# A change to a kernel

A Trainium2 kernel in Tile. Each change is traced through the code before it is run; then its result is given, and at the end why.

## The inputs

From the reference program:

~~~python
D_MODEL = 1024
BATCH = 1
SEQ = 256
DEPTH = 2
HEAD_DIM = 64
NSA_HEADS = 8
NSA_GROUPS = 2
CMP_BLOCK = 32
CMP_STRIDE = 16
CMP_HIDDEN = 256
SEL_BLOCK = 64
SEL_TOPK = 8
NSA_WINDOW = 512
SWA_HEADS = 8
SWA_GROUPS = 2
SWA_WINDOW = 128
FOX_HEADS = 8
FOX_GATE_BIAS = 3.0
Q_BLOCK = 128
REL_BUCKETS = 32
REL_MAX_DIST = 128
D_FF = 2816
N_BRANCH = 3
LN_EPS = 1e-5
DN_ALPHA = (2 * DEPTH) ** 0.25
DN_BETA = (8 * DEPTH) ** -0.25
W_A = NSA_HEADS * HEAD_DIM
KV_A = NSA_GROUPS * HEAD_DIM
W_B = SWA_HEADS * HEAD_DIM
KV_B = SWA_GROUPS * HEAD_DIM
W_C = FOX_HEADS * HEAD_DIM
D_IN = W_A + 6 * KV_A + 3 * NSA_HEADS + W_B + 2 * KV_B + 3 * W_C + FOX_HEADS
N_MIXERS = 2
SSD_D_INNER = 2 * D_MODEL
SSD_HEAD_DIM = 64
SSD_N_HEADS = SSD_D_INNER // SSD_HEAD_DIM
SSD_N_GROUPS = 4
SSD_HEADS_PER_GROUP = SSD_N_HEADS // SSD_N_GROUPS
SSD_D_STATE = 128
SSD_D_CONV = 4
SSD_CHUNK = 128
SSD_CONV_DIM = SSD_D_INNER + 2 * SSD_N_GROUPS * SSD_D_STATE
ATT_HEAD_DIM = 64
ROPE_THETA = 500000.0
def setup_inputs(seed=0):
    out = dict(first_inputs(seed))
    for name, value in second_inputs(seed + 1).items():
        if name != "x":
            out[name + "_2"] = value
    return out
def setup_inputs(seed=0):
    import zlib
    import numpy as np
    out = dict(_drawn_inputs(seed))
    spreads = {}
    factors = {'cmp_pe_k': 28.302,
     'cmp_pe_v': 5.167,
     'swa_sinks': 7.675,
     'fox_b_f': 39.64,
     'b_gate': 51.826,
     'ssd_conv_b_2': 3.151,
     'ssd_d_2': 30.103,
     'ssd_norm_w_2': 5.033,
     'moe_b_router_group_2': 18.366,
     'moe_b_router_expert_2': 6.492}
    for name, (base, spread) in spreads.items():
        noise = np.random.default_rng([zlib.crc32(name.encode()), seed]).standard_normal(out[name].shape)
        drawn = base * np.exp(spread * noise) if base else spread * noise
        out[name] = jnp.asarray(drawn.astype(out[name].dtype))
    for name, factor in factors.items():
        out[name] = (out[name] * factor).astype(out[name].dtype)
    return out
~~~

## The kernel

This version passes the check below. Parts that the changes do not touch are left out, as marked.

~~~python
import math
from contextlib import ExitStack, contextmanager
import numpy as np
import concourse.bass as bass
import concourse.tile as tile
from concourse import mybir
from concourse._compat import with_exitstack
F32 = mybir.dt.float32
F32R = mybir.dt.float32r
I32 = mybir.dt.int32
AF = mybir.ActivationFunctionType
ALU = mybir.AluOpType
AX = mybir.AxisListType
PSUM = bass.MemoryType.PSUM
D = 1024
# ... lines 16 to 22 stand in the diff
TAIL = 4
MTAIL = 4
SC2 = 2
DTAIL = 2
W2 = 4
F = 2816
DEPTH = 2
ALPHA = float((2 * DEPTH) ** 0.25)
LN_EPS = 1e-5
RMS_EPS = 1e-5
NEG = -1e30
TWO_PI = (6.28125, 0.0019350051879882812, 3.0199159819e-07)
PI_DOWN = 3.1415925
@with_exitstack
def tile_stack(ctx: ExitStack, tc: tile.TileContext, a: dict, out: bass.AP):
    nc = tc.nc
    def pool(name, bufs, space=bass.MemoryType.SB, side=None):
        return tc.tile_pool(name=name, bufs=bufs, space=space, side=side, reuse_waits="tile")
    const = ctx.enter_context(pool(name="const", bufs=1))
    wraw = ctx.enter_context(pool(name="wraw", bufs=NRAW))
    whl = ctx.enter_context(pool(name="whl", bufs=NSPLIT))
    xp = ctx.enter_context(pool(name="xp", bufs=1))
    def raw_tile(shape, name="w"):
        return wraw.tile(shape, F32, tag="w", name=name)
    behind = {}
    order = mybir.DependencyInfo(mybir.DependencyClass.NoSync, mybir.DependencyReason.DATA)
    def split_tile(shape):
        t = whl.tile([128, 2] + list(shape[1:]), F32R, tag="w8", name="whl")
        return t[:, 0], t[:, 1]
    def follow(x, *before):
        for y in before:
            if y is not None:
# ... lines 55 to 65 left out
    def split(w, shape):
        hi, lo = split_tile(shape)
        after_norm(nc.scalar.activation(out=hi, in_=w, func=AF.Copy),
                   nc.vector.tensor_tensor(out=lo, in0=w, in1=hi.bitcast(F32), op=ALU.subtract))
        return hi, lo
    def xh(c, t=None):
        return X["h"][:, :, c, :] if t is None else X["h"][:, t, c, :]
    def xl(c, t=None):
        return X["l"][:, :, c, :] if t is None else X["l"][:, t, c, :]
    def acc_half(accs, t, wh, wl, mh, ml, first, last):
        for hf in range(2):
            hs = slice(hf * 512, (hf + 1) * 512)
            mm3(accs[t][hf], mh[:, t * 128:(t + 1) * 128], ml[:, t * 128:(t + 1) * 128], wh[:, hs], wl[:, hs], first=first, last=last, skip=True)
    def acc_second(accs, c, n, wh, wl, mh, ml):
        for t in range(2):
            acc_half(accs, t, wh, wl, mh, ml, first=(c == 0), last=(c == n - 1))
    def acc_tiles(p, name, tags=None):
        return [[p.tile([128, 512], F32, tag=(tags or name) + str(2 * t + hf), name=f"{name}{2 * t + hf}") for hf in range(2)] for t in range(2)]
    def tail_half(accs, ks):
        def f(t):
            ts = slice(t * 128, (t + 1) * 128)
            for hf in range(2):
                hs = slice(hf * 512, (hf + 1) * 512)
                for n, (wh, wl, mh, ml) in enumerate(ks):
                    mm3(accs[t][hf], mh[:, ts], ml[:, ts], wh[:, hs], wl[:, hs], first=False, last=(n == len(ks) - 1), skip=True)
        return f
    def project_group(tiles, ws):
        for c in range(KC):
            for i, (wh, wl, n) in enumerate(ws):
                mm3(tiles[i // 2][0:n, i % 2, :], wh[:, c], wl[:, c], xh(c), xl(c),
                    first=(c == 0 and i % 2 == 0), last=(c == KC - 1), skip=True)
        return [tiles[i // 2][:, i % 2, :] for i in range(len(ws))]
    def load_cols(src, c0, n=256):
        t = raw_tile([128, KC, n])
        behind["load"] = nc.sync.dma_start(out=t, in_=src[:, c0:c0 + n].rearrange("(c p) m -> p c m", p=128))
        return t
    def load_rows(src, r0, n=2):
        t = raw_tile([128, n, D])
        nc.sync.dma_start(out=t, in_=src[r0 * 128:(r0 + n) * 128, :].rearrange("(c p) m -> p c m", p=128))
        return t
    def mm3(o, wh, wl, xh, xl, first, last, skip=False):
        nc.tensor.matmul(out=o, lhsT=wh, rhs=xh, start=first, stop=False, skip_group_check=skip)
        nc.tensor.matmul(out=o, lhsT=wh, rhs=xl, start=False, stop=False, skip_group_check=skip)
        return nc.tensor.matmul(out=o, lhsT=wl, rhs=xh, start=False, stop=last, skip_group_check=skip)
# ... lines 110 to 112 left out
    nc.vector.memset(ones, 1.0 / D)
# ... lines 114 to 121 left out
    def load_params(pp, pq):
        rows = []
        for name, pat in prow:
            ap = a[name].rearrange(pat, p=128)
            rows.append((name, ap, ap.shape[0]))
        base = 0
        stage = []
        for i in range(2):
            t = pp.tile([128, 128], F32, tag="prow", name=f"prow{i}")
            nc.vector.memset(t, 0.0)
            stage.append(t)
# ... lines 133 to 151 left out
    X = {}
    def x_tile(key, shape=(128, 2, KC, 128), dtype=F32R):
        return xp.tile(list(shape), dtype, tag="x" + key, name="x" + key)
    X["k"] = xp.tile([128, 2, D], F32, tag="xk", name="xk")
    def new_x():
        X["h"], X["l"] = x_tile("h"), x_tile("l")
    def turn_x(trp, t, hf, src, tag):
        ps = trp.tile([128, 4, 128], F32, tag=tag, name="xps")
        for c in range(4):
            nc.tensor.transpose(ps[:, c, :], src[:, c * 128:(c + 1) * 128], ident)
        cs = slice(hf * 4, hf * 4 + 4)
        return (nc.scalar.activation(out=X["h"][:, t, cs, :], in_=ps, func=AF.Copy),
                nc.vector.tensor_tensor(out=X["l"][:, t, cs, :], in0=ps, in1=X["h"][:, t, cs, :].bitcast(F32), op=ALU.subtract))
    last_tanh = []
    def tanh(out, in_, **kw):
        last_tanh[:-3] = []
        last_tanh.append(nc.scalar.activation(out=out, in_=in_, func=AF.Tanh, **kw))
# ... lines 169 to 172 left out
    def warm(out, n, after):
        for _ in range(n):
            x = nc.tensor.matmul(out=out, lhsT=ones, rhs=ones.unsqueeze(1).to_broadcast([128, 2, 128]), start=True, stop=True,
                                 skip_group_check=True)
            tc.add_manual_dep(x.ins, after.ins.name, order, reason="clock")
    def spread(ap):
        return ap.unsqueeze(0).to_broadcast([128, ap.shape[0]])
    def by_rows(ap):
        return ap.rearrange("p (k f) -> p f k", k=4)
    def finish(accs, last, scale, g, b, trp, tag="tr", room=None, dealt=False, was_dealt=False, write=None, loaded=False, before=(None, None)):
        behind["act0"], behind["dve0"] = before
        with pool(name="lnt", bufs=2) as tmp, ExitStack() as own:
            if room is not None:
                room = own.enter_context(pool(name="lnr", bufs=1, side=room))
                gb = room.tile([128, 2, D], F32, name="gb")
                r = room.tile([128, 2, D], F32, name="lnx")
            else:
                gb = raw_tile([128, 2, D], "gb")
                r = X["k"]
            for i, p in enumerate((g, b)):
# ... lines 193 to 197 left out
            if write is None:
# ... lines 199 to 207 left out
            def summed(t, hf):
                hs = slice(hf * 512, (hf + 1) * 512)
                k, z = X["k"][:, t, hs], r[:, t, hs]
                if was_dealt:
                    dve(V.scalar_tensor_tensor(out=flat(z), in0=by_rows(k), scalar=ALPHA * scale, in1=flat(accs[t][hf]), op0=ALU.mult, op1=ALU.add))
                else:
                    dve(V.scalar_tensor_tensor(out=z, in0=k, scalar=ALPHA * scale, in1=accs[t][hf], op0=ALU.mult, op1=ALU.add))
                dve(V.bn_stats(out=sm[t][0][:, hf * 6:hf * 6 + 6], in_=z))
            def centred(t):
# ... lines 217 to 223 left out
                for hf in range(2):
                    hs = slice(hf * 512, (hf + 1) * 512)
                    dve(V.scalar_tensor_tensor(out=r[:, t, hs], in0=r[:, t, hs], scalar=mv[:, 0:1], in1=gb[:, 0, hs], op0=ALU.subtract, op1=ALU.mult))
# ... lines 227 to 229 left out
            def scaled(t, hf):
                hs = slice(hf * 512, (hf + 1) * 512)
                y, bias, rs = r[:, t, hs], gb[:, 1, hs], sm[t][2]
                k = y if write is not None else X["k"][:, t, hs]
# ... lines 234 to 237 left out
                if write is not None:
# ... lines 239 to 246 left out
            if write is None:
# ... lines 248 to 252 left out
            if write is None:
# ... lines 254 to 262 left out
    def ffn(w1, w2, g, b, setup=None):
        NG = F // 256
        with pool(name="accps", bufs=1, space=PSUM) as aps, pool(name="gups", bufs=1, space=PSUM) as gps, \
                pool(name="trps", bufs=2, space=PSUM) as trp, pool(name="ffnt", bufs=2) as tmp:
            if setup is not None:
                setup = setup(trp)
            raw, hs, marked = {}, {}, []
            def load(G):
                for q in range(2):
                    t = raw_tile([128, 4, 2, 256])
                    for i in range(2):
                        c0 = i * F + G * 256
                        nc.sync.dma_start(out=t[:, :, i, :], in_=w1[q * 512:(q + 1) * 512, c0:c0 + 256].rearrange("(c p) m -> p c m", p=128))
                    raw[G, q] = t
                raw[G, 2] = load_rows(w2, 2 * G)
            def gate_up(G):
# ... lines 279 to 282 left out
                ws = []
                for k in range(0, KC, 2):
                    w = raw[G, k // 4][:, k % 4:k % 4 + 2].rearrange("p c i m -> p c (i m)")
                    hi, lo = split(w, [128, 2, 512])
                    ws += [(hi[:, i, :], lo[:, i, :]) for i in range(2)]
                turns = [(k, t) for t in range(2) for k in range(KC)] if G == 0 else [(k, t) for k in range(KC) for t in range(2)]
                for k, t in turns:
                    mm3(gu[:, t, :], xh(k, t), xl(k, t), *ws[k], first=(k == 0), last=(k == KC - 1), skip=True)
# ... lines 291 to 297 left out
            def turned(G, e):
                ps = trp.tile([128, 2, S], F32, tag="tr", name="hT")
# ... lines 300 to 303 left out
                hl = tmp.tile([128, 2, S], F32R, tag="hlo", name="hlo", bufs=3)
# ... lines 305 to 308 left out
            def down(G):
                hh, hl = hs.pop(G)
                return [split(raw[G, 2][:, j, :], [128, D]) + (hh[:, j, :], hl[:, j, :]) for j in range(2)]
            load(0)
            for G in range(NG):
# ... lines 314 to 324 left out
                if G == 1:
                    two = [aps.tile([128, 2, 512], F32, tag=f"acc{t}", name=f"acc{t}") for t in range(2)]
                    accs = [[a_[:, hf, :] for hf in range(2)] for a_ in two]
# ... lines 328 to 369 left out
    def setup_mix(pp, pq):
# ... lines 371 to 397 left out
        ps = pq.tile([16, TW], F32, tag="tr", name="ptr")
# ... lines 399 to 405 left out
        ts = [bias_tile(pp, h, nc.gpsimd, 8) for h in range(8)]
# ... lines 407 to 411 left out
    def token_mix(l):
        w_in, w_gate, w_out = a["w_in"][l], a["w_gate"][l], a["w_out"][l]
        with ExitStack() as st:
# ... lines 415 to 420 left out
            pop = st2.enter_context(pool(name="pop", bufs=2, space=PSUM))
            def load(src, c0, n=256):
                t = raw_tile([128, KC, n])
                nc.sync.dma_start(out=t, in_=src[:, c0:c0 + n].rearrange("(c p) m -> p c m", p=128))
                return t
# ... lines 426 to 468 left out
            def branch_gate(r):
                gt = ap_.tile([128, 2, D], F32, tag="gt", name="gt", bufs=1)
                for hf in range(2):
# ... lines 472 to 474 left out
                    ws = []
# ... lines 476 to 489 left out
            def branch_out(r, w, pair, oh, ol, gt, done=None):
                for q in range(2):
                    t = raw_tile([128, 4, 512])
                    cs = slice(q * 512, q * 512 + 512)
# ... lines 494 to 498 left out
                    ws = []
# ... lines 500 to 503 left out
                    for i in range(2):
                        ts = slice(i * 128, (i + 1) * 128)
# ... lines 506 to 515 left out
            gt = branch_gate(0)
            t = load(w_in, 512)
            ws = []
# ... lines 519 to 523 left out
            for n, ps in enumerate(project_group([pps.tile([128, 2, S], F32, tag="pp", name="pp") for _ in range(2)], ws)):
# ... lines 525 to 531 left out
            def compress_load(i, nm):
                w1 = a[f"cmp_{nm}_w1"][l].rearrange("(h i d) m -> h d i m", h=2, d=64)
                ts = []
# ... lines 535 to 542 left out
            def compress(i, ts):
                hp4 = scp.tile([128, 256], F32, tag="sc", name="hid4")
                for k in range(16):
                    o = k % 4 * 32
                    nc.tensor.matmul(out=hp4[o:o + 32], lhsT=blk[:, i, k, :], rhs=ts[k // 8][:, k % 8, :], start=(k < 4), stop=(k >= 12),
                                     skip_group_check=True, tile_position=(0, o))
# ... lines 549 to 562 left out
                hT = wk.tile([128, 2, 2, 4, 32], F32, tag="hidT", name="hidT", bufs=1)
# ... lines 564 to 568 left out
            ts, w2 = compress_load(0, "k")
            hT = compress(0, ts)
# ... lines 571 to 589 left out
            ts, w2 = compress_load(1, "v")
            hT = compress(1, ts)
# ... lines 592 to 623 left out
                s = wk.tile([128, 2, 4, 32], F32, tag="cs", name="cs", bufs=1)
# ... lines 625 to 719 left out
            gt = branch_gate(1)
# ... lines 721 to 753 left out
            gt = branch_gate(2)
# ... lines 755 to 757 left out
            accs = acc_tiles(acp, "macc")
            mh = [ap_.tile([128, 4, S], F32R, tag=k, name="mh", bufs=n) for k, n in (("q", 2), ("ka", 1))]
            ml = [ap_.tile([128, 4, S], F32R, tag=k, name="ml", bufs=n) for k, n in (("q", 2), ("kb", 1))]
            def done(q, t):
# ... lines 762 to 764 left out
                ts = slice(t * 128, (t + 1) * 128)
# ... lines 766 to 777 left out
    DI, HS, GS = 2048, 32, 4
# ... lines 779 to 795 left out
        ps = pp.tile([128, S], F32, tag="pp", name="pp")
# ... lines 797 to 808 left out
    def ssd(g, b):
        w_in, w_out = a["ssd_w_in_2"][0], a["ssd_w_out_2"][0]
        with ExitStack() as st:
# ... lines 812 to 832 left out
            ts = [load_cols(w_in, DI + 2048 + i * 256) for i in range(2)]
            early = [acp.tile([128, 2, S], F32, tag=f"sacc{i}", name="early") for i in range(2)]
            for c, ps in enumerate(project_group(early, [cols(t, k * 128) for t in ts for k in range(2)])):
                conv(ps, 16 + c, bc[:, 0, c, :])
            t = raw_tile([128, KC, 32])
# ... lines 838 to 850 left out
            nc.vector.tensor_tensor(out=da, in0=dt, in1=arow.unsqueeze(1).to_broadcast([128, 2, HS]), op=ALU.mult)
# ... lines 852 to 855 left out
            nc.tensor.matmul(out=ps, lhsT=da[:, 0, :], rhs=tri, start=True, stop=False, skip_group_check=True)
            nc.tensor.matmul(out=ps[:, 128:256], lhsT=da[:, 1, :], rhs=tri[:, 0:128], start=False, stop=True, skip_group_check=True)
# ... lines 858 to 860 left out
            cs = big.tile([128, 2, HS], F32, name="cs")
# ... lines 862 to 865 left out
            nc.vector.tensor_copy(out=cs, in_=ps)
# ... lines 867 to 881 left out
            def mix(j, xs, csb, y):
                e = wk.tile([128, 2, 384], F32, tag="e", name="e")
                for k in range(2):
                    h = 2 * j + k
                    nc.scalar.activation(out=e[:, k, 0:256], in_=csb[:, h % 4, :], func=AF.Relu, bias=cs[:, 0, h:h + 1], scale=-1.0)
                    nc.scalar.activation(out=e[:, k, 256:384], in_=csb[:, h % 4, 128:256], func=AF.Relu, bias=cs[:, 1, h:h + 1], scale=-1.0)
                nc.scalar.activation(out=e, in_=e, func=AF.Exp, scale=-1.0)
                nc.vector.tensor_tensor(out=e, in0=e, in1=cbm[:, j // 4, :].unsqueeze(1).to_broadcast([128, 2, 384]), op=ALU.mult)
# ... lines 890 to 893 left out
                nc.vector.tensor_tensor(out=xr, in0=pt.rearrange("p i (h d) -> p i h d", h=2),
                                        in1=dth[:, :, 2 * j:2 * j + 2].unsqueeze(3).to_broadcast([128, 2, 2, 64]), op=ALU.mult)
                yp = yps.tile([128, S], F32, tag="y", name="yp")
                for part in range(2):
                    for k in range(2):
                        o = yp[k * 64:k * 64 + 64]
                        if part == 0:
                            nc.tensor.matmul(out=o, lhsT=xr[:, 0, k, :], rhs=e[:, k, 0:256], start=True, stop=False, skip_group_check=True)
                        else:
                            nc.tensor.matmul(out=o[:, 128:256], lhsT=xr[:, 1, k, :], rhs=e[:, k, 256:384], start=False, stop=True,
                                             skip_group_check=True)
                nc.vector.scalar_tensor_tensor(out=y, in0=xs, scalar=dcol[:, j:j + 1], in1=yp, op0=ALU.mult, op1=ALU.add)
            accs = acc_tiles(acp, "sacc")
            parts = {}
            rows = {}
            def normed(k, y):
# ... lines 910 to 914 left out
                ms = late.tile([128, S], F32, tag="ms", name="ms", bufs=1)
                nc.vector.tensor_scalar(out=ms, in0=ps, scalar1=2.0, scalar2=None, op0=ALU.mult)
                rs = rsqrt_tile(late, ms, eps_r)
                for j in range(4):
                    nc.vector.scalar_tensor_tensor(out=y[:, j, :], in0=y[:, j, :], scalar=col("ssd_norm_w_2", 4 * k + j), in1=rs,
                                                   op0=ALU.mult, op1=ALU.mult)
                    yh = late.tile([128, S], F32R, tag="yh", name="yh", bufs=5 + TAIL)
                    yl = late.tile([128, S], F32R, tag="yl", name="yl", bufs=5 + TAIL)
                    nc.scalar.activation(out=yh, in_=y[:, j, :], func=AF.Copy)
                    nc.vector.tensor_tensor(out=yl, in0=y[:, j, :], in1=yh.bitcast(F32), op=ALU.subtract)
                    parts[4 * k + j] = (yh, yl)
            def out_w(j):
                if j % 2 == 0:
                    rows[0] = load_rows(w_out, j)
                return split(rows[0][:, j % 2, :], [128, D]) + parts.pop(j)
            for k in range(GS):
                y = late.tile([128, 4, S], F32, tag="yg", name="yg")
                for i in range(2):
                    csb = wk.tile([128, 4, S], F32, tag="csb", name="csb")
                    p = 2 * k + i
                    nc.scalar.dma_start(out=csb, in_=csd[4 * p:4 * p + 4, :].unsqueeze(0).to_broadcast([128, 4, S]))
                    tx = load_cols(w_in, DI + p * 256)
                    if p == 4:
                        behind["early"] = behind["load"]
                    tz = load_cols(w_in, p * 256)
                    for c in range(2):
# ... lines 941 to 950 left out
                        if 0 < k < 3:
                            acc_second(accs, j - 4, 16, *out_w(j - 4))
# ... lines 953 to 955 left out
            for j in range(8, 16 - TAIL):
                acc_second(accs, j, 16, *out_w(j))
# ... lines 958 to 961 left out
            finish(accs, tail_half(accs, tail), 1.0, g, b, trp, room="left", dealt=True, loaded=True)
    def dilated(g_, b_):
        wq, wo = a["attn_w_qkv_2"][0], a["attn_w_o_2"][0]
        with ExitStack() as st:
# ... lines 966 to 974 left out
            pop = st2.enter_context(pool(name="pop", bufs=1, space=PSUM))
# ... lines 976 to 982 left out
            nc.scalar.dma_start(out=pi, in_=a["positions_2"].to_broadcast([128, S]))
# ... lines 984 to 988 left out
            nc.vector.tensor_scalar(out=kk, in0=kk, scalar1=12582912.0, scalar2=None, op0=ALU.subtract)
# ... lines 990 to 1004 left out
            def load128(c0):
                t = raw_tile([128, KC, 128])
                behind["load"] = nc.sync.dma_start(out=t, in_=wq[:, c0:c0 + 128].rearrange("(c p) m -> p c m", p=128))
                return t
            def rope(ps, scale, dst=None, kz=None):
                f = wk.tile([128, S], F32, tag="rf", name="rf")
                nc.scalar.activation(out=f, in_=ps, func=AF.Copy, scale=scale)
# ... lines 1012 to 1016 left out
                if dst is not None:
                    nc.vector.tensor_tensor(out=dst, in0=f, in1=t, op=ALU.add)
                else:
                    for k in range(2):
                        pr = slice(k * 64, k * 64 + 64)
                        nc.vector.tensor_tensor(out=kz[pr, k, :], in0=f[pr], in1=t[pr], op=ALU.add)
            kzs = []
            for i in range(6):
# ... lines 1025 to 1027 left out
                kzs.append(kz)
            def heads(j):
                qs, ks, vs = [], [], []
                for p in range(3):
                    c0 = p * 1536 + j * 128
                    if j == 2 and p == 0:
                        behind["early"] = behind["load"]
# ... lines 1035 to 1040 left out
                    nc.scalar.activation(out=f, in_=ps, func=AF.Copy)
# ... lines 1042 to 1046 left out
                    qs.append(q)
                    ks.append(kz)
                    vs.append(v)
                return qs, ks, vs
            def attention(j, qs, ks, vs, scp, ptp, pop):
                pts = []
                for k in range(2):
                    m = wk.tile([128, 16], F32, tag="m", name="m")
                    ss = []
                    for p in range(3):
# ... lines 1057 to 1060 left out
                        for i, (sl, bs) in enumerate(((slice(0, 128), masks[:, p, 128:256]), (slice(128, 384), masks[:, p, :]))):
# ... lines 1062 to 1064 left out
                        ss.append(s)
                    for p in range(3):
                        for i, sl in enumerate((slice(0, 128), slice(128, 384))):
# ... lines 1068 to 1073 left out
                    for p in range(3):
                        for i, sl in enumerate((slice(0, 128), slice(128, 384))):
# ... lines 1076 to 1080 left out
                        nc.scalar.activation(out=pT, in_=pt, func=AF.Copy)
                        js.append(pT)
                    pts.append(js)
                po = pop.tile([128, S], F32, tag="po", name="po")
                for p in range(3):
                    for part in range(2):
                        for k in range(2):
                            o = po[k * 64:k * 64 + 64]
                            v = vs[p][:, part, k * 64:k * 64 + 64]
                            if part == 0:
                                nc.tensor.matmul(out=o, lhsT=v, rhs=pts[k][p][:, 0:256], start=(p == 0), stop=False, skip_group_check=True)
                            else:
                                nc.tensor.matmul(out=o[:, 128:256], lhsT=v, rhs=pts[k][p][:, 256:384], start=False, stop=(p == 2),
                                                 skip_group_check=True)
                nc.scalar.activation(out=oh[:, j, :], in_=po, func=AF.Copy)
                nc.vector.tensor_tensor(out=ol[:, j, :], in0=po, in1=oh[:, j, :].bitcast(F32), op=ALU.subtract)
            for j in range(3):
                attention(j, *heads(j), scp, ptp, pop)
# ... lines 1099 to 1101 left out
            acp = st.enter_context(pool(name="dacc", bufs=1, space=PSUM))
            accs = acc_tiles(acp, "dacc")
            with pool(name="scp2", bufs=SC2, space=PSUM) as scp, pool(name="ptp2", bufs=3 - SC2, space=PSUM) as ptp, \
                    pool(name="pop2", bufs=1, space=PSUM) as pop:
                rows = {}
                def out_w(j):
                    if j % 2 == 0:
                        rows[0] = load_rows(wo, j)
                    return split(rows[0][:, j % 2, :], [128, D]) + (oh[:, j, :], ol[:, j, :])
                attention(3, *parts, scp, ptp, pop)
                for j in range(4 - DTAIL):
                    acc_second(accs, j, 4, *out_w(j))
                ops = [out_w(j) for j in range(4 - DTAIL, 4)]
            st3.close()
# ... lines 1116 to 1122 stand in the diff
    rb = const.tile([128, DEPTH, 36], F32, name="rb")
    def setup_moe():
        nc.gpsimd.dma_start(out=iota, in_=a["c_iota"])
        for l in range(DEPTH):
            for h in range(2):
                nc.gpsimd.dma_start(out=rw[:, l, h * 4:h * 4 + 4, 0:4], in_=a["moe_w_router_group_2"][l][h * 512:(h + 1) * 512, :].rearrange("(p k) m -> p k m", k=4))
                nc.gpsimd.dma_start(out=rw[:, l, h * 4:h * 4 + 4, 4:36], in_=a["moe_w_router_expert_2"][l][h * 512:(h + 1) * 512, :].rearrange("(p k) m -> p k m", k=4))
            nc.gpsimd.dma_start(out=rb[:, l, 0:4], in_=spread(a["moe_b_router_group_2"][l]))
            nc.gpsimd.dma_start(out=rb[:, l, 4:36], in_=spread(a["moe_b_router_expert_2"][l]))
        yield
    def router_parts(rp, l):
        rs = rp.tile([128, KC, 72], F32R, name="rs")
        follow(nc.scalar.activation(out=rs[:, :, 0:36], in_=rw[:, l], func=AF.Copy), behind["act"])
        follow(nc.vector.tensor_tensor(out=rs[:, :, 36:72], in0=rw[:, l], in1=rs[:, :, 0:36].bitcast(F32), op=ALU.subtract), behind["dve"])
        return rs
    def moe(l, g_, b_, rs, write=False):
        w_g, w_u, w_d = a["moe_w_gate_2"][l], a["moe_w_up_2"][l], a["moe_w_down_2"][l]
        with ExitStack() as st:
            acp = st.enter_context(pool(name="eacc", bufs=1, space=PSUM))
            accs = acc_tiles(acp, "eacc")
# ... lines 1143 to 1145 left out
            mp = st3.enter_context(pool(name="em", bufs=2, space=PSUM))
            st4 = st.enter_context(ExitStack())
            ahead = [st4.enter_context(pool(name=f"ahead{i}", bufs=1)) for i in range(AHEAD)]
            gup = st4.enter_context(pool(name="egu", bufs=1, space=PSUM))
            def T(shape, name, dtype=F32):
                return rt.tile(shape, dtype, name=name)
            turn = [-1]
            slots = [(s[0], int(s[1:] or 0)) for s in ORDER[l].split()]
            pt = mp.tile([128, 2, 72], F32, tag="m", name="lgp")
            for t in range(2):
                for c in range(KC):
                    nc.tensor.matmul(out=pt[:, t, :], lhsT=xh(c, t), rhs=rs[:, c, :], start=(c == 0 and t == 0), stop=False, skip_group_check=True)
                    nc.tensor.matmul(out=pt[:, t, 0:36], lhsT=xl(c, t), rhs=rs[:, c, 0:36], start=False, stop=(c == KC - 1 and t == 1), skip_group_check=True)
# ... lines 1159 to 1161 left out
            nc.vector.tensor_tensor(out=lo, in0=pt[:, :, 36:72], in1=rb[:, l, :].unsqueeze(1).to_broadcast([128, 2, 36]), op=ALU.add)
# ... lines 1163 to 1169 left out
                nc.vector.tensor_copy(out=f, in_=ix)
                return v, f
            gv, gi = top(lg[:, :, 0:8], "g")
            far = T([128, 2, 4], "far")
            for i in range(2):
                nc.vector.tensor_scalar(out=far[:, i, :], in0=iota[:, 0:4], scalar1=gi[:, i, 0:1], scalar2=-3.0e38,
                                        op0=ALU.not_equal, op1=ALU.mult)
            lm = T([128, 2, NE], "lm")
            nc.vector.tensor_tensor(out=lm.rearrange("p i (g j) -> p i g j", g=4), in0=lg[:, :, 8:40].rearrange("p i (g j) -> p i g j", g=4),
                                    in1=far.unsqueeze(3).to_broadcast([128, 2, 4, 8]), op=ALU.add)
            ev, ei = top(lm, "e")
            mk = T([128, 2, NE], "mk")
            for i in range(2):
# ... lines 1183 to 1189 stand in the diff
            nc.tensor.matmul(out=ps[:, 1, :], lhsT=tri[:, 0:128], rhs=mk[:, 1, :], start=True, stop=False)
            nc.tensor.matmul(out=ps[:, 1, :], lhsT=allones, rhs=mk[:, 0, :], start=False, stop=True)
            nc.tensor.matmul(out=ps[:, 2, :], lhsT=allones, rhs=mk[:, 0, :], start=True, stop=False)
            x = nc.tensor.matmul(out=ps[:, 2, :], lhsT=allones, rhs=mk[:, 1, :], start=False, stop=True)
            warm(gup.tile([128, HID], F32, tag="u", name="idle")[:, 0:256], W2, x)
            rk = T([128, 2, NE], "rk")
            nc.vector.tensor_tensor(out=rk, in0=ps[:, 0:2, :], in1=mk, op=ALU.mult)
            nc.vector.tensor_scalar(out=rk, in0=rk, scalar1=-1.0, scalar2=None, op0=ALU.add)
            gt = T([128, 2, NE], "gt")
            def weights():
                ge = T([128, 2, 4], "ge")
                nc.vector.tensor_tensor(out=ge, in0=lg[:, :, 0:4], in1=gv[:, :, 0:1].to_broadcast([128, 2, 4]), op=ALU.subtract)
                nc.scalar.activation(out=ge, in_=ge, func=AF.Exp)
                gw = T([128, 2], "gw")
                nc.vector.reduce_sum(out=gw, in_=ge, axis=AX.X)
                nc.vector.reciprocal(out=gw, in_=gw)
                w2 = T([128, 2, 2], "w2")
                nc.vector.tensor_tensor(out=w2, in0=ev[:, :, 0:2], in1=ev[:, :, 0:1].to_broadcast([128, 2, 2]), op=ALU.subtract)
                nc.scalar.activation(out=w2, in_=w2, func=AF.Exp)
                wsum = T([128, 2], "wsum")
                nc.vector.reduce_sum(out=wsum, in_=w2, axis=AX.X)
                nc.vector.reciprocal(out=wsum, in_=wsum)
                nc.vector.tensor_tensor(out=wsum, in0=wsum, in1=gw, op=ALU.mult)
                nc.vector.tensor_tensor(out=w2, in0=w2, in1=wsum.unsqueeze(2).to_broadcast([128, 2, 2]), op=ALU.mult)
                g1 = T([128, 2, NE], "g1")
                for i in range(2):
                    for k, g in enumerate((gt, g1)):
                        nc.vector.tensor_scalar(out=g[:, i, :], in0=iota[:, 0:NE], scalar1=ei[:, i, k:k + 1], scalar2=w2[:, i, k:k + 1],
                                                op0=ALU.is_equal, op1=ALU.mult)
                nc.vector.tensor_tensor(out=gt, in0=gt, in1=g1, op=ALU.add)
# ... lines 1220 to 1223 left out
            gtb = T([128, 2, 8], "gtb")
            def beyond():
                nov = T([128, NE], "nov")
                fst = T([128, NE], "fst")
                nc.vector.tensor_scalar(out=nov, in0=cnt, scalar1=float(CAP), scalar2=None, op0=ALU.is_gt)
                for k in (2, 3):
                    nc.vector.scalar_tensor_tensor(out=nov, in0=cnt, scalar=float(k * CAP), in1=nov, op0=ALU.is_gt, op1=ALU.add)
# ... lines 1231 to 1233 left out
                nc.vector.tensor_tensor(out=fst, in0=fst, in1=nov, op=ALU.subtract)
# ... lines 1235 to 1237 left out
                ibv = iota[:, 0:NOV].unsqueeze(2).to_broadcast(bs)
                nc.vector.tensor_tensor(out=s2, in0=ibv, in1=fst.unsqueeze(1).to_broadcast(bs), op=ALU.subtract)
                nc.vector.tensor_scalar(out=sel, in0=s2, scalar1=0.0, scalar2=None, op0=ALU.is_ge)
                lt2 = T([128, NOV, NE], "lt2")
                nc.vector.tensor_tensor(out=lt2, in0=s2, in1=nov.unsqueeze(1).to_broadcast(bs), op=ALU.is_lt)
                nc.vector.tensor_tensor(out=sel, in0=sel, in1=lt2, op=ALU.mult)
                nc.vector.tensor_scalar(out=s2, in0=s2, scalar1=float(CAP), scalar2=float(CAP), op0=ALU.mult, op1=ALU.add)
                nc.vector.tensor_tensor(out=s2, in0=s2, in1=sel, op=ALU.mult)
                base = T([128, NOV], "base")
                nc.vector.reduce_sum(out=base, in_=s2, axis=AX.X)
                nc.vector.tensor_tensor(out=lt2, in0=sel, in1=iota[:, 0:NE].unsqueeze(1).to_broadcast(bs), op=ALU.mult)
                nc.vector.reduce_sum(out=fb[:, 0:NOV], in_=lt2, axis=AX.X)
                nc.vector.tensor_copy(out=ib, in_=fb[0:1, :])
                nc.vector.memset(rkb, 0.0)
                nc.vector.memset(gtb, 0.0)
                for i in range(2):
                    for src, dst in ((rk, rkb), (gt, gtb)):
                        nc.vector.tensor_tensor(out=lt2, in0=sel, in1=src[:, i, :].unsqueeze(1).to_broadcast(bs), op=ALU.mult)
                        nc.vector.reduce_sum(out=dst[:, i, 0:NOV], in_=lt2, axis=AX.X)
                    nc.vector.tensor_tensor(out=rkb[:, i, 0:NOV], in0=rkb[:, i, 0:NOV], in1=base, op=ALU.subtract)
            done = {}
            def first_copy(k):
                return nc.vector.tensor_copy if k == 0 else (lambda out, in_: nc.scalar.activation(out=out, in_=in_, func=AF.Copy))
            def phase(*ins):
                for x in ins:
                    if done.get("pe") is not None:
# ... lines 1264 to 1287 stand in the diff
                for h in range(2):
                    for w, o in ((wg, gps), (wu, ups)):
                        for c in range(4):
                            for e in range(n):
                                ms.append(nc.tensor.matmul(
                                    out=o[e * CAP:(e + 1) * CAP], lhsT=xg[:, h * 4 + c, e * CAP:(e + 1) * CAP],
                                    rhs=w[e][h][:, c, :], start=(h + c == 0), stop=(h == 1 and c == 3), skip_group_check=True))
                phase(*ms)
# ... lines 1296 to 1303 stand in the diff
                phase(*[nc.tensor.transpose(ht[:, c, 0:P], t[0:P, c // 2 * 256 + c % 2:(c // 2 + 1) * 256:2], ident[0:P, 0:P])
# ... lines 1305 to 1312 stand in the diff
                    for hf, yp in enumerate(yps):
                        for c in (c0, c0 + 1):
                            for e in range(n):
                                ms.append(nc.tensor.matmul(out=yp[e * CAP:(e + 1) * CAP], lhsT=hT[:, c, e * CAP:(e + 1) * CAP],
# ... lines 1317 to 1330 stand in the diff
            def next_tile(shape):
                turn[0] += 1
                kind, i = slots[turn[0] % len(slots)]
                if kind == "r":
                    return raw_tile(shape)
                if kind == "s":
# ... lines 1337 to 1347 stand in the diff
                            t = next_tile([128, 4, HID])
                            x = nc.sync.dma_start(out=t, in_=w[k][h * 512:(h + 1) * 512, :].rearrange("(p c) m -> p c m", p=128))
# ... lines 1350 to 1379 stand in the diff
                    with tc.For_i(0, total, 1) as b:
                        ex = nc.sync.value_load(ib[0:1, bass.ds(b, 1)], min_val=0, max_val=NE - 1)
# ... lines 1382 to 1391 stand in the diff
                        done["pe"] = None
                        for f in gather(os, CAP, xg):
                            f()
# ... lines 1395 to 1424 stand in the diff
            finish(accs, combine, 1.0, g_, b_, mp, tag="m", room="left", was_dealt=True, write=out if write else None, before=(done["t"], done["hT"]))
    with pool(name="inps", bufs=4, space=PSUM) as ips:
        new_x()
        table("exp_and_others")
        for t in range(2):
            nc.sync.dma_start(out=X["k"][:, t, :], in_=a["x"][0, t * 128:(t + 1) * 128, :])
        for t in range(2):
            for hf in range(2):
                turn_x(ips, t, hf, X["k"][:, t, hf * 512:(hf + 1) * 512], "tr")
    def setup_all(ips):
        with pool(name="setp", bufs=2) as inp:
            parts = [load_params(inp, ips), setup_mix(inp, ips), setup_ssd(), setup_moe()]
            for k in range(3):
# ... lines 1438 to 1489 left out
def kernel(**inputs):
# ... lines 1491 to 1494 left out
    for name, arr in list((n, inputs[n]) for n in _INS) + list(constants().items()):
        arr = np.ascontiguousarray(arr)
        arrays[f"in_{name}_dram"] = arr
        aps[name] = nc.dram_tensor(f"in_{name}_dram", arr.shape, mybir.dt.from_np(arr.dtype), kind="ExternalInput").ap()
    o = nc.dram_tensor("out_0_dram", (S, D), mybir.dt.from_np(np.dtype("float32")), kind="ExternalOutput").ap()
# ... lines 1500 to 1502 left out
    return np.asarray(r.results[0]["out_0_dram"]).reshape(1, S, D)
~~~

## The check

Each version is built for the chip and then run in the instruction-level simulator with its race detector on. The run must end, and the outputs must be finite and agree with the reference within bounds. A version can fail by a data race, a semaphore race, a deadlock, NaN or inf, wrong values, a read of memory that it has not written, or a refusal by the build. The simulator fills memory that was never written with NaN and refuses most reads of bytes that still belong to an earlier tile. Tile gives a tile its slot at its first write; tiles of one tag take their slots in the order in which the code first writes them, while other ready work may be reordered; a deadlock over slots is found when the kernel is built.

## Change 1, to the kernel above

~~~diff
--- before.py
+++ after.py
@@ -16,7 +16,7 @@
 S = 256
 KC = D // 128
 NRAW = 4
-ORDER = ("a6 r r r r a5 a4 a3 s s s s s s s s a2 a1 a0 x0 x1", "a6 a5 r r r r a4 a3 a2 a1 a0 s s s s s s s s x0 x1")
+ORDER = ("a4 r r r r a3 a2 a1 s s s s s s s s a0", "a4 a3 r r r r a2 a1 a0 s s s s s s s s")
 SETUPG = (2, 5, 8)
 NSPLIT = 8
 AT_HAND = 4
@@ -1116,7 +1116,7 @@
             trp = st.enter_context(pool(name="dtrp", bufs=2, space=PSUM))
             finish(accs, tail_half(accs, ops), 1.0, g_, b_, trp, room="left", dealt=True)
     NE, CAP, HID, NOV = 32, 64, 512, 7
-    AHEAD = 7
+    AHEAD = 5
     U32 = mybir.dt.uint32
     iota = const.tile([128, 64], F32, name="iota")
     rw = const.tile([128, DEPTH, KC, 36], F32, name="rw")
@@ -1183,7 +1183,10 @@
                 a0 = wk.tile([128, NE], F32, tag="a0", name="a0")
                 nc.vector.tensor_scalar(out=a0, in0=iota[:, 0:NE], scalar1=ei[:, i, 0:1], scalar2=None, op0=ALU.is_equal)
                 nc.vector.scalar_tensor_tensor(out=mk[:, i, :], in0=iota[:, 0:NE], scalar=ei[:, i, 1:2], in1=a0, op0=ALU.is_equal, op1=ALU.add)
-            xt = X["k"]
+            xt = [x_tile(k, (128, 2, D)) for k in "hl"]
+            for i in range(2):
+                nc.scalar.activation(out=xt[0][:, i, :], in_=X["k"][:, i, :], func=AF.Copy)
+                nc.gpsimd.tensor_tensor(out=xt[1][:, i, :], in0=X["k"][:, i, :], in1=xt[0][:, i, :].bitcast(F32), op=ALU.subtract)
             ps = mp.tile([128, 3, NE], F32, tag="m", name="rkp")
             allones = tri[:, 128:256]
             nc.tensor.matmul(out=ps[:, 0, :], lhsT=tri[:, 0:128], rhs=mk[:, 0, :], start=True, stop=True)
@@ -1264,24 +1267,26 @@
                         tc.add_manual_dep(x.ins, done["pe"].ins.name, order, reason="phase")
                 done["pe"] = ins[-1]
             def gather(os, P, xg):
-                def half(q):
-                    ps = mp.tile([128, 4, 128], F32, tag="m", name="xgp")
+                def step(q):
+                    ps = mp.tile([128, 2, 256], F32, tag="m", name="xgp")
                     ms = []
-                    for c in range(4):
+                    for c in range(2):
+                        cs = slice((q * 2 + c) * 128, (q * 2 + c + 1) * 128)
                         for i in range(2):
-                            ms.append(nc.tensor.matmul(out=ps[:, c, 0:P], lhsT=xt[:, i, (q * 4 + c) * 128:(q * 4 + c + 1) * 128], rhs=os[i],
-                                                       start=(i == 0), stop=(i == 1)))
+                            for k in range(2):
+                                ms.append(nc.tensor.matmul(out=ps[:, c, 0:P], lhsT=xt[k][:, i, cs], rhs=os[i], start=(i + k == 0), stop=(i + k == 2)))
                     phase(*ms)
-                    first_copy(1 - q)(out=xg[:, q * 4:q * 4 + 4, 0:P], in_=ps[:, :, 0:P])
-                return [lambda q=q: half(q) for q in range(2)]
-            def run(xg, ogs, loads, n, then=()):
+                    first_copy(1 - q % 2)(out=xg[:, q * 2:q * 2 + 2, 0:P], in_=ps[:, :, 0:P])
+                return [lambda q=q: step(q) for q in range(4)]
+            def run(xg, ogs, loads, n, then=((), ())):
                 P = n * CAP
                 wg, wu, wd = loads
-                then = list(then)
                 ogp = mp.tile([128, S], F32, tag="m", name="ogp")
                 phase(*[nc.tensor.transpose(ogp[0:P, i * 128:(i + 1) * 128], ogs[i], ident) for i in range(2)])
-                og = wk.tile([128, S], F32, tag="og", name="og", bufs=1)
+                og = wk.tile([128, S], F32R, tag="og", name="og")
+                ogl = wk.tile([128, S], F32R, tag="ogl", name="ogl")
                 nc.scalar.activation(out=og[0:P], in_=ogp[0:P], func=AF.Copy, scale=0.5)
+                nc.vector.scalar_tensor_tensor(out=ogl[0:P], in0=ogp[0:P], scalar=0.5, in1=og[0:P].bitcast(F32), op0=ALU.mult, op1=ALU.subtract)
                 gps = gup.tile([128, HID], F32, tag="g", name="gps")
                 ups = gup.tile([128, HID], F32, tag="u", name="ups")
                 ms = []
@@ -1296,8 +1301,8 @@
                 t = wk.tile([128, HID], F32, tag="t", name="t", bufs=1)
                 tanh(out=t[0:P], in_=gps[0:P], scale=0.5)
                 done["t"] = last_tanh[-1]
-                if then:
-                    then.pop(0)()
+                for f in then[0]:
+                    f()
                 nc.vector.scalar_tensor_tensor(out=t[0:P], in0=t[0:P], scalar=1.0, in1=gps[0:P], op0=ALU.add, op1=ALU.mult)
                 nc.vector.tensor_tensor(out=t[0:P], in0=t[0:P], in1=ups[0:P], op=ALU.mult)
                 ht = mp.tile([128, 4, 128], F32, tag="m", name="htp")
@@ -1305,8 +1310,8 @@
                         for c in range(4)])
                 hT = wk.tile([128, 4, 128], F32, tag="hT", name="hT", bufs=1)
                 done["hT"] = nc.vector.tensor_copy(out=hT[:, :, 0:P], in_=ht[:, :, 0:P])
-                if then:
-                    then.pop(0)()
+                for f in then[1]:
+                    f()
                 yps = [mp.tile([128, 512], F32, tag="m", name="yp") for hf in range(2)]
                 ms = []
                 for c0 in range(0, 4, 2):
@@ -1317,14 +1322,16 @@
                                                            rhs=wd[e][c // 2][:, c % 2, hf * 512:(hf + 1) * 512], start=(c == 0), stop=(c == 3),
                                                            skip_group_check=True))
                 phase(*ms)
-                ys = [wk.tile([128, 512], F32, tag=k, name="y", bufs=1) for k in ("t", "hT")]
+                yh, yl = ([wk.tile([128, 512], F32R, tag=f"{k}{hf}", name=k, bufs=1) for hf in range(2)] for k in ("yh", "yl"))
                 for hf, yp in enumerate(yps):
-                    nc.scalar.activation(out=ys[hf][0:P], in_=yp[0:P], func=AF.Copy)
+                    nc.scalar.activation(out=yh[hf][0:P], in_=yp[0:P], func=AF.Copy)
+                    nc.vector.tensor_tensor(out=yl[hf][0:P], in0=yp[0:P], in1=yh[hf][0:P].bitcast(F32), op=ALU.subtract)
                 first = not done.get("sum")
                 done["sum"] = True
                 def combine(t):
-                    return [nc.tensor.matmul(out=accs[t][hf], lhsT=og[0:P, t * 128:(t + 1) * 128], rhs=ys[hf][0:P], start=first, stop=True,
-                                             skip_group_check=True) for hf in range(2)]
+                    ts = slice(t * 128, (t + 1) * 128)
+                    return [nc.tensor.matmul(out=accs[t][hf], lhsT=w[0:P, ts], rhs=y[hf][0:P], start=(first and n == 0), stop=(n == 2), skip_group_check=True)
+                            for hf in range(2) for n, (w, y) in enumerate(((og, yh), (og, yl), (ogl, yh)))]
                 return combine
             def add(combine):
                 phase(*combine(0), *combine(1))
@@ -1337,11 +1344,11 @@
                     return whl.tile(shape, F32, tag="w8", name="whl")
                 if kind == "a":
                     return ahead[i].tile(shape, F32, tag="a", name="wa")
-                return x_tile("hl"[i], shape, F32)
-            def load(ws):
-                wg, wu, wd = [], [], []
+                raise ValueError(kind)
+            def load_up(ws):
+                wg, wu = [], []
                 for e in ws:
-                    wg.append([]), wu.append([]), wd.append([])
+                    wg.append([]), wu.append([])
                 for h in range(2):
                     for k, dst in ((0, wg), (1, wu)):
                         for e, w in enumerate(ws):
@@ -1350,30 +1357,36 @@
                             if turn[0] < len(slots) and "early" in behind:
                                 tc.add_manual_dep(x.ins, behind["early"].ins.name, order, reason="the weights at hand first")
                             dst[e].append(t)
+                return wg, wu
+            def load_down(ws):
+                wd = [[] for _ in ws]
                 for h in range(2):
                     for e, w in enumerate(ws):
                         t = next_tile([128, 2, D])
                         nc.sync.dma_start(out=t, in_=w[2][h * 256:(h + 1) * 256, :].rearrange("(p c) m -> p c m", p=128))
                         wd[e].append(t)
-                return wg, wu, wd
-            def places(q):
+                return wd
+            def load(ws):
+                return *load_up(ws), load_down(ws)
+            def places(d):
                 os = []
                 for i in range(2):
-                    o = wk.tile([128, 2, CAP], F32, tag=f"ot{i}", name="ot")
-                    nc.vector.tensor_tensor(out=o, in0=iota[:, 0:CAP].unsqueeze(1).to_broadcast([128, 2, CAP]),
-                                            in1=rk[:, i, 2 * q:2 * q + 2].unsqueeze(2).to_broadcast([128, 2, CAP]), op=ALU.is_equal)
+                    o = wk.tile([128, 4, CAP], F32R, tag=f"ot{i}", name="ot")
+                    nc.vector.tensor_tensor(out=o, in0=iota[:, 0:CAP].unsqueeze(1).to_broadcast([128, 4, CAP]),
+                                            in1=rk[:, i, 4 * d:4 * d + 4].unsqueeze(2).to_broadcast([128, 4, CAP]), op=ALU.is_equal)
                     os.append(o)
                 return os
             def weighted(q, os):
                 ogs = []
                 for i, o in enumerate(os):
                     og = wk.tile([128, 2, CAP], F32, tag=f"ogt{i}", name="ogt", bufs=1)
-                    nc.vector.tensor_tensor(out=og, in0=o, in1=gt[:, i, 2 * q:2 * q + 2].unsqueeze(2).to_broadcast([128, 2, CAP]), op=ALU.mult)
+                    nc.vector.tensor_tensor(out=og, in0=o[:, q % 2 * 2:q % 2 * 2 + 2, :].bitcast(F32),
+                                            in1=gt[:, i, 2 * q:2 * q + 2].unsqueeze(2).to_broadcast([128, 2, CAP]), op=ALU.mult)
                     ogs.append(og.rearrange("p e s -> p (e s)"))
                 return ogs
-            def gather_pair(os):
-                xg = wk.tile([128, KC, 128], F32, tag="xg", name="xg", bufs=1)
-                return xg, gather([o.rearrange("p e s -> p (e s)") for o in os], 2 * CAP, xg)
+            def gather_four(os):
+                xg = wk.tile([128, KC, 256], F32, tag="xg", name="xg", bufs=1)
+                return xg, gather([o.rearrange("p e s -> p (e s)") for o in os], 4 * CAP, xg)
             def more():
                 total = nc.values_load(ib[0:1, 7:8], min_val=0, max_val=NOV)
                 with tc.If(total > 0):
@@ -1382,10 +1395,10 @@
                         ld = load([tuple(w[bass.ds(ex, 1)].rearrange("o r m -> (o r) m") for w in (w_g, w_u, w_d))])
                         os, ogs = [], []
                         for i in range(2):
-                            o = wk.tile([128, CAP], F32, tag=f"ot{i}", name="ov")
+                            o = wk.tile([128, CAP], F32R, tag=f"ot{i}", name="ov")
                             og = wk.tile([128, CAP], F32, tag=f"ogt{i}", name="ogv", bufs=1)
                             nc.vector.tensor_scalar(out=o, in0=iota[:, 0:CAP], scalar1=rkb[:, i, bass.ds(b, 1)], scalar2=None, op0=ALU.is_equal)
-                            nc.vector.tensor_scalar(out=og, in0=o, scalar1=gtb[:, i, bass.ds(b, 1)], scalar2=None, op0=ALU.mult)
+                            nc.vector.tensor_scalar(out=og, in0=o.bitcast(F32), scalar1=gtb[:, i, bass.ds(b, 1)], scalar2=None, op0=ALU.mult)
                             os.append(o)
                             ogs.append(og)
                         xg = next_tile([128, KC, 256])
@@ -1395,30 +1408,41 @@
                         add(run(xg, ogs, ld, 1))
                         done["pe"] = None
             NP = NE // 2
+            combine = None
             for q in range(NP):
-                ld = load([(w_g[e], w_u[e], w_d[e]) for e in (2 * q, 2 * q + 1)])
+                ws = [(w_g[e], w_u[e], w_d[e]) for e in (2 * q, 2 * q + 1)]
+                ld = load_up(ws)
+                if q < NP - 1:
+                    ld += (load_down(ws),)
                 if q == 0:
                     os = places(0)
                     weights()
-                    xg, steps = gather_pair(os)
+                    xg, steps = gather_four(os)
                     for f in steps:
                         f()
                 if q == NP - 1:
+                    add(combine)
+                    combine = None
                     more()
+                    ld += (load_down(ws),)
                 ogs = weighted(q, os)
-                steps = ()
-                if q < NP - 1:
-                    os = places(q + 1)
-                    hold = {}
-                    def first_half(os=os, hold=hold):
-                        hold["xg"], hold["steps"] = gather_pair(os)
-                        hold["steps"][0]()
-                    steps = (first_half, lambda hold=hold: hold["steps"][1]())
-                combine = run(xg, ogs, ld, 2, steps)
-                if q < NP - 1:
-                    add(combine)
-                if q < NP - 1:
-                    xg = hold["xg"]
+                one, two = [], []
+                if q % 2 == 1 and q < NP - 1:
+                    os = places(q // 2 + 1)
+                    hold = []
+                    def start(os=os, hold=hold):
+                        hold[:] = gather_four(os)
+                        hold[1][0]()
+                    one += [start, lambda hold=hold: hold[1][1]()]
+                    two += [lambda hold=hold: hold[1][2]()]
+                if combine is not None:
+                    one.append(lambda f=combine: phase(*f(0)))
+                    two.append(lambda f=combine: phase(*f(1)))
+                if q % 2 == 1 and q < NP - 1:
+                    two.append(lambda hold=hold: hold[1][3]())
+                combine = run(xg[:, :, q % 2 * 128:], ogs, ld, 2, (one, two))
+                if q % 2 == 1 and q < NP - 1:
+                    xg = hold[0]
                 if q == 1:
                     beyond()
             st4.close()
~~~

### Trace

1. The hunks, in order.
- `ORDER`: 17 slots per layer instead of 21; `x0 x1` and `a5 a6` are dropped.
- `AHEAD` 7 to 5: two SBUF pools fewer.
- `xt`: two F32R tiles `[128,2,D]` on `xp` tags `xh`, `xl`, written by ScalarE and GpSimd.
- `gather`: four steps, PSUM tag `m` tile `[128,2,256]`, F32R matmuls.
- `run`: `og`, `ogl` in F32R, `then` becomes two lists.
- `yh`, `yl`: four new F32R tags; `combine` issues three matmuls per bank.
- `next_tile` loses the `x` kind; `load` splits into `load_up` and `load_down`.
- `places`, `gather_four`: four experts at a time, `xg` `[128,KC,256]`; `weighted` takes two of the four.
- `more`: `o` in F32R.
- Main loop: `combine` of pair q is deferred into run q+1; the last `load_down` comes after `more()`.

2. Does `xt` take slots still in use? Tags `xh`, `xl` have one slot each. Their last readers in `moe` are the router matmuls into `pt` through `xh(c, t)`, `xl(c, t)`, which need nothing from `xt`. The size is 2·1024·4 = 8192 B, equal to `(128,2,KC,128)`. Apart from the subtraction that builds `xt[1]`, `xt` is read only in `gather`, and `finish`, where it asks for the tags, does so after the last gather. The hand-over is acyclic.

3. Is the GpSimd write of `xt[1]` legal? All three operands are in SBUF, so the PSUM ban on GpSimd is not touched. The output dtype is float32r; the Trainium skill does not say whether GpSimd may write it. This point stays open.

4. The gather by hand. For q=3, c=1, `cs` is 896:1024, inside D. The pairs (i,k) run (0,0),(0,1),(1,0),(1,1): `start` holds only at the first and `stop` only at the last. The tile is 2·256·4 = 2048 B, one bank. The start for c=1 clears the bits of the whole bank after group c=0 is complete; the Trainium skill, "PSUM — Partial Sum Buffer", states that only bits are cleared, so the data of c=0 survives. `os` is 0 or 1, exact in F32R, and hi plus lo rebuilds x. In `more`, P=64 and `ps[:, c, 0:64]` fits.

5. Column mapping. `places(d)` covers experts 4d to 4d+3; d reaches `13 // 2 + 1` = 7, so `rk[:, i, 28:32]` is the end. Run q reads `xg[:, :, q % 2 * 128:]`, and `weighted` reads `o[:, q % 2 * 2:q % 2 * 2 + 2, :]` with `gt[..., 2q:2q+2]`. For q=5, d=2, the experts are 10 and 11 in both. At odd q `weighted(q, os)` runs before `os` is rebound. The indices agree.

6. `xg` has `bufs=1`. At q=1 the new tile is first written in `start`, called in `then[0]`, after the gate and up matmuls of run 1, the last readers of the old tile. Steps 0 and 1 are in `one`, steps 2 and 3 in `two`, so all eight chunks are written before run 2. At q=15 the tile gathered during run 13 lives across `more()`, which takes its own `xg` from `next_tile`; no clash of tags.

7. The deferred `combine`. `og` drops the `bufs=1` override and the new `ogl` has none; the line that opens `wk` is left out. With the deferral, `og` of q is read in `then` of run q+1, after `og` of q+1 is written, so two slots let both be live in the order written. The passing code overrides with `bufs=1` and the diff removes it exactly here, which points to a default of at least 2. With one slot, the ScalarE write of `og` would have to come after `f(1)`, which is phased behind the `ht` transposes that need `tanh`; the ready `tanh` may be reordered ahead of that write. `yh`, `yl` of q are read by `f(0)`, `f(1)`, phased before the down matmuls of q+1, and rewritten only after those. One slot suffices there.

8. Accumulation into `accs`. `first` is true for q=0 only and is captured in the closure. Each `accs[t][hf]` is its own bank and gets `start` at n=0 once. `f(0)`, `f(1)` of q=0 run in run 1, before any other. Pairs 0 to 13 are added in runs 1 to 14, pair 14 by `add(combine)` before `more()`, pair 15 by `finish`. Every pair is counted once. The terms og·yh + og·yl + ogl·yh match `mm3`. The output covers 128 partitions, contraction P=128 or 64.

9. Tag `m`, two banks, in run 1: `ogp`, `xgp` step 0, step 1, `ht`, step 2, step 3, `yp0`, `yp1`. Each tile's readers (the `og`/`ogl` writes, `first_copy`, the `hT` copy) depend only on earlier TensorE phases. ScalarE and VectorE read one `yp` bank, but `yl` reads `yh`, which orders them; `ogl` reads `og` likewise.

10. Weight slots. Each pair takes 8 up tiles and 4 down tiles, 12 of a ring of 17. Up to the last pair, tile n reuses the slot of tile n−17, which belongs to pair q−1 or q−2, whose matmuls precede those of pair q. `r` has 4 entries for `NRAW` 4, `s` has 8 for `NSPLIT` 8, `a0` to `a4` match `AHEAD`. Each tile is 8192 B.

11. The last trip, layer 0. Pairs 0 to 14 use turns 0 to 179. `load_up` takes 180 to 187, positions 10 to 16 and 0: six `s`, `a0`, `a4`. These stay live across `more()`. The loop body takes 4+2+1 = 7 tiles, turns 188 to 194, positions 1 to 7: four `r`, `a3 a2 a1`, all free. `load_down` takes positions 8 to 11: four `s`. The last readers of the six held `s` tiles are the gate and up matmuls of run 15; two of the four down tiles find free slots, and two follow those matmuls, which do not need them. Layer 1: held positions 10 to 16 are seven `s` and 0 is `a4`; the body takes `a3`, four `r`, `a2`, `a1`; the down tiles take `a0` and three `s`, one free and two released by the up matmuls. Moving `load_down` behind `more()` is what avoids 12+7 = 19 > 17.

12. SBUF. Freed: two `ahead` pools, 16 KiB. Added per partition: `xg` +4 KiB, `yh`/`yl` +8 KiB, `og` +1, `ogl` +2, `ot0`/`ot1` +2 KiB at two slots: 17 KiB. Net growth is about 1 KiB; the total cannot be formed because pool lines are left out.

13. Tags `ot0`, `ot1` around `more()`: the d=7 tile is read by `weighted(15, os)` afterwards and holds one slot, while the body needs one more. The passing code held the tile of `places(15)` across `more()` in the same way with the default count, so that default is at least 2, which also closes step 7.

14. Weighing. No slot cycle, stale read or index error follows from the printed lines. The open points are build refusals: the float32r write on GpSimd and the 1 KiB growth. The riskiest new access is the deferred read of `og`, `yh`, `yl`, closed by `og = wk.tile([128, S], F32R, tag="og", name="og")` having two slots and by `phase(*f(1))` preceding the down matmuls. The forecast is a pass.

Verdict before the run: it passes the check (chance of passing: 66 in 100).

### Result

The version passed the check. It also gave the right result on a Trainium2 chip.

## Why change 1 passed

A near version deadlocked:

~~~text
DeadlockException: Deadlock detected!
Tile whl_16261 (needed by I-16233, BassTileConditionalBlock from kernel.py::1390) is waiting for a slot of tag 'w8' of pool 'whl' (bufs=8); only 6 of that tag's slots are held (by whl_16183, whl_16185, whl_16187, whl_16189, whl_16191, whl_16193), but this control-flow block can't start until as many are free as its body uses.
Tile w_16645 (needed by I-16646, InstDMACopy from kernel.py::1007) is waiting for a slot of tag 'w' (without tag= or offset=, a tile's tag is its name) of pool 'wraw' (bufs=4); all of that tag's slots are held by w_16199, w_16201, w_16203, w_16205.
[cut]
~~~

From that version to this one (the hunks that bear on the fault; 2 others are left out):

~~~diff
--- before.py
+++ after.py
@@ -1349,8 +1346,8 @@
                     return ahead[i].tile(shape, F32, tag="a", name="wa")
                 raise ValueError(kind)
-            def load(ws):
-                wg, wu, wd = [], [], []
+            def load_up(ws):
+                wg, wu = [], []
                 for e in ws:
-                    wg.append([]), wu.append([]), wd.append([])
+                    wg.append([]), wu.append([])
                 for h in range(2):
                     for k, dst in ((0, wg), (1, wu)):
@@ -1361,4 +1358,7 @@
                                 tc.add_manual_dep(x.ins, behind["early"].ins.name, order, reason="the weights at hand first")
                             dst[e].append(t)
+                return wg, wu
+            def load_down(ws):
+                wd = [[] for _ in ws]
                 for h in range(2):
                     for e, w in enumerate(ws):
@@ -1366,5 +1366,7 @@
                         nc.sync.dma_start(out=t, in_=w[2][h * 256:(h + 1) * 256, :].rearrange("(p c) m -> p c m", p=128))
                         wd[e].append(t)
-                return wg, wu, wd
+                return wd
+            def load(ws):
+                return *load_up(ws), load_down(ws)
             def places(d):
                 os = []
@@ -1409,5 +1411,8 @@
             combine = None
             for q in range(NP):
-                ld = load([(w_g[e], w_u[e], w_d[e]) for e in (2 * q, 2 * q + 1)])
+                ws = [(w_g[e], w_u[e], w_d[e]) for e in (2 * q, 2 * q + 1)]
+                ld = load_up(ws)
+                if q < NP - 1:
+                    ld += (load_down(ws),)
                 if q == 0:
                     os = places(0)
@@ -1420,4 +1425,5 @@
                     combine = None
                     more()
+                    ld += (load_down(ws),)
                 ogs = weighted(q, os)
                 one, two = [], []
~~~

The change holds most narrowly at the last pair. The ring shrinks to 17 slots, each pair takes 12 tiles, and the body of `more()` takes 7. The line that keeps it right is `ld += (load_down(ws),)` placed after `more()`. Only the 8 tiles of `load_up` (turns 180 to 187) then stay live across the block. In layer 0 these are six `s`, `a0` and `a4`, and the body takes four `r` and `a3 a2 a1`, all free.

The near version calls `load` for all 12 tiles before `more()`. By recount for layer 0, turns 180 to 191 hold six `s`, `a0`, `a4` and all four `r`. The body then takes turns 192 to 198: `a3 a2 a1` and four `s`, with only two of eight free. The holders are read only by run 15, which follows the block. The message matches: 6 slots of `w8` held, and four tiles holding all of tag `w`, likely those down tiles.

The deciding rule comes from the message: a control-flow block cannot start until as many slots of a tag are free as its body uses. The deadlock was found at build, so no program reached a chip. The two versions also differ in 2 hunks that are left out, so no run of the `load_down` move alone is shown.

The trace in hindsight. Step 11 decided it: its recount of turns 180 to 194 and of 12+7 = 19 > 17 matches the near version's message, six `w8` slots held. 

Steps 7 and 13 rested on the left-out line that opens `wk`; two slots were inferred, and the pass bears out that at least two exist. Step 12 used the same inferred count and formed no total. The result settles both open doubts: the float32r write on GpSimd (step 3) built and gave right values on the chip, and the SBUF growth fits.

To carry over. When a change shrinks a rotating set of weight slots or moves loads around a `tc.If` or `tc.For_i` block, count per tag the tiles held across the block that its body does not use and the tiles its body allocates; where any are so held, their sum must not exceed that tag's `bufs`.
